# A change to a kernel

A Trainium2 kernel in raw Bass. Each change is traced through the code before it is run; then its result is given, and at the end why.

## The inputs

From the reference program:

~~~python
D_MODEL = 1024
BATCH = 1
SEQ = 512
DEPTH = 1
N_META = 16
ATTN_HEADS = 4
ATTN_HEAD_DIM = 64
ATTN_VALUE_DIM = 2 * ATTN_HEAD_DIM
ATTN_WIDTH = ATTN_HEADS * ATTN_VALUE_DIM
CONV_WIDTH = D_MODEL - ATTN_WIDTH
CONV_K = 3
MIX_WIDTH = ATTN_WIDTH + CONV_WIDTH
IN_PROJ_WIDTH = 3 * ATTN_WIDTH + 3 * CONV_WIDTH
N_EXPERTS = 16
EC_CAPACITY_FACTOR = 2
D_FF_EXPERT = 2 * D_MODEL
ROPE_THETA = 10000.0
Q_BLOCK = 128
NORM_EPS = 1e-6
DEPTH_2 = 2
CHUNK = 64
N_MEM = 256
N_A_LAYERS = DEPTH_2 // 2
N_B_LAYERS = DEPTH_2 - N_A_LAYERS
EPS = 1e-6
M_HEADS = 4
M_HEAD_DIM = D_MODEL // M_HEADS
M_WIDTH = M_HEADS * M_HEAD_DIM
CONV_W = 4
B_HEADS = 8
QK_NOPE = 128
QK_ROPE = 64
QK_HEAD = QK_NOPE + QK_ROPE
V_HEAD = 128
B_WIDTH = B_HEADS * V_HEAD
Q_LORA = 384
KV_LORA = 256
MEM_HEADS = 4
MEM_HEAD_DIM = 128
MEM_WIDTH = MEM_HEADS * MEM_HEAD_DIM
A_IN = 2 * M_WIDTH + 3 * M_WIDTH + 2 * M_HEADS + 2 * MEM_WIDTH
B_IN = Q_LORA + B_WIDTH + 2 * MEM_WIDTH
A_MIX = M_WIDTH + MEM_WIDTH
def setup_inputs(seed=0):
    out = dict(first_inputs(seed))
    for name, value in second_inputs(seed + 1).items():
        if name != "x":
            out[name + "_2"] = value
    return out
def setup_inputs(seed=0):
    import zlib
    import numpy as np
    out = dict(_drawn_inputs(seed))
    spreads = {}
    factors = {'lambda_q1': 8.0,
     'attn_subln_g': 4.578,
     'ffn_norm_g': 4.658,
     'a_norm_2': 6.581,
     'a_conv_b_2': 64.0,
     'a_ig_bias_2': 200.0,
     'a_h_norm_2': 8.0,
     'b_norm_2': 8.0,
     'b_q_lat_norm_2': 8.0,
     'b_q_gain_2': 8.0,
     'kv_norm_2': 8.0,
     'kv_lat_norm_2': 8.0,
     'k_gain_2': 8.0,
     'mem_norm_2': 8.0,
     'mem_q_gain_2': 8.0,
     'mem_k_gain_2': 8.0}
    for name, (base, spread) in spreads.items():
        noise = np.random.default_rng([zlib.crc32(name.encode()), seed]).standard_normal(out[name].shape)
        drawn = base * np.exp(spread * noise) if base else spread * noise
        out[name] = __import__('jax').numpy.asarray(drawn.astype(out[name].dtype))
    for name, factor in factors.items():
        out[name] = (out[name] * factor).astype(out[name].dtype)
    return out
~~~

## The kernel

This version passes the check below. Parts that the changes do not touch are left out, as marked.

~~~python
from contextlib import ExitStack
import numpy as np
import concourse.bass as bass
from concourse import mybir
F32 = mybir.dt.float32
F32R = mybir.dt.float32r
U32 = mybir.dt.uint32
ALU = mybir.AluOpType
ACT = mybir.ActivationFunctionType
AX = mybir.AxisListType
P = 128
D = 1024
KD = D // P
META = 16
SEQ = 512
L1 = META + SEQ
TILES1 = [(i * P, min(P, L1 - i * P)) for i in range(-(-L1 // P))]
TILES2 = [(i * P, P) for i in range(SEQ // P)]
# ... lines 19 to 21 left out
AH, AV = 4, 128
# ... lines 23 to 25 left out
FH = FF // 2
ROUNDS = -(-CAP // 8)
MEM = 256
MH, MDH = 4, 256
MW = MH * MDH
MEMH, MEMD = 4, 128
# ... lines 32 to 46 left out
def fixed_tables():
# ... lines 48 to 57 left out
    after = (i[:, None] > i[None, :])
# ... lines 59 to 68 left out
class Steps:
    def __init__(self, sem):
        self.sem, self.count = sem, 0
    def on(self, engine):
        def step(ins):
            self.count += 1
            ins.then_inc(self.sem, 1)
            engine.wait_ge(self.sem, self.count)
        return step
class Machine:
    def __init__(self, nc, ctx, dram):
        self.nc, self.ctx, self.dram = nc, ctx, dram
        self.stage, self.stage_sems, self.cooling = 0, [], []
# ... lines 82 to 85 left out
        self.ring = self.at("ring", [P, NSLOT, SLOT], self.ring_at)
        self.low_ring = self.ring_at + 6 * SLOT * 4
# ... lines 88 to 95 left out
        self.after = self.masks[:, 3 * P:4 * P]
# ... lines 97 to 104 left out
        self.gate_bias = self.keep("gate_bias", [P, 2 * MH])
        self.arena = self.keep_end
        self.dve_steps = Steps(self.lasting("dve_step"))
# ... lines 108 to 114 stand in the diff
        self.experts_sent = 0
        self.expert_loaded = [self.lasting(f"expert_loaded{i}") for i in range(NPIECE)]
    def lasting(self, name):
        return self.ctx.enter_context(self.nc.semaphore(name))
    def sem(self, name):
        s = self.nc.alloc_semaphore(name)
        self.stage_sems.append(s)
        return s
    def close(self):
        for s in self.cooling:
            self.nc.release_semaphore(s)
        for s in self.stage_sems:
            self.nc.gpsimd.sem_clear(s)
        self.cooling, self.stage_sems = self.stage_sems, []
        self.stage += 1
    def at(self, name, shape, offset, dt=F32):
# ... lines 131 to 149 left out
    def block_view(self, n):
        _, k, cols = self.blocks[n]
        flat = self.ring[:, 3 * (n % 2):3 * (n % 2) + 3, :].rearrange("p a b -> p (a b)")
        return flat[:, 0:k * cols].rearrange("p (k c) -> p k c", k=k)
    def send_blocks(self, sp, upto):
        while self.sent < min(upto, len(self.blocks)):
            n = self.sent
# ... lines 157 to 165 stand in the diff
            half = 1 if j < 8 else 0
            i = j if j < 8 else j - 12
            w = w_up if i % 2 else w_gate
            src = w[0, e, 2 * P * (i // 2):2 * P * (i // 2 + 1), half * FH:(half + 1) * FH]
        else:
            half = 0 if j < 12 else 1
            i = j - 8 if j < 12 else j - 20
            src = w_down[0, e, half * FH + 2 * P * i:half * FH + 2 * P * (i + 1), :]
        if len(src.shape) == 3:
            src = src.rearrange("o (k p) c -> p (o k) c", p=P)
        else:
            src = src.rearrange("(k p) c -> p k c", p=P)
        sp.dma_start(self.pieces[:, slot, :].rearrange("p (k c) -> p k c", k=2), src).then_inc(
# ... lines 179 to 186 left out
def wait_counted(engine, sem, value, passed):
    engine.wait_ge(sem, value)
    engine.sem_inc(passed, 1)
def spread(ap, n):
    p, k = ap.shape
    return ap.unsqueeze(2).to_broadcast([p, k, n])
class Unit:
    def __init__(self, job, u, engine, bank):
# ... lines 195 to 202 stand in the diff
        self.low = m.sem(f"{name}_low")
        self.used = m.sem(f"{name}_used")
        self.ready = m.sem(f"{name}_ready")
        self.out = {"act": m.sem(f"{name}_act_took"), "dve": m.sem(f"{name}_dve_took")}
        self.steps, self.units, self.first_unit = [], [], []
        count, n_ready, ring, last_in = {"act": 0, "dve": 0}, 0, 0, {}
        for j, job in enumerate(jobs):
            _, k, cols = self.block(j)
            n_units = self.main_units(j)
            self.first_unit.append(len(self.units))
# ... lines 213 to 219 stand in the diff
                unit.count = count[unit.engine]
                unit.before = last_in.get(unit.bank)
                last_in[unit.bank] = unit
                assert unit.before is None or unit.before.place <= s0 + self.ns - 1, name
                if unit is new[-1]:
# ... lines 225 to 233 left out
    def block(self, j):
        return self.m.blocks[self.first + j]
    def count_blocks(self):
        last = 0
# ... lines 238 to 241 left out
    def place_splits(self, slots):
        tokens = max(self.tokens(job) for job in self.jobs)
        self.w_split = [self.m.at(f"{self.name}_w{i}", [P, 2, 512], at, F32R) for i, at in enumerate(slots)]
# ... lines 245 to 252 left out
    def wait_low(self, pe, s):
        pe.wait_ge(self.low, self.low_count(s + 1))
    @staticmethod
    def tokens(job):
        return 512 if "split" in job else job["act"].shape[2]
    def main_units(self, j):
        job = self.jobs[j]
        if job["kind"] == "features":
            return -(-self.block(j)[2] // P)
        return len(job["tiles"])
    def psum(self, unit):
        bank = self.m.ps[:, unit.bank, :]
        job = self.jobs[unit.job]
        if job["kind"] == "features":
            return bank[0:min(P, self.block(unit.job)[2]), 0:self.tokens(job)]
        return bank[0:job["tiles"][unit.u][1], 0:self.block(unit.job)[2]]
# ... lines 269 to 274 stand in the diff
            if key in self.jobs[j]:
                return self.jobs[j][key](k)
        return self.a_split[s % self.ns]
    def multiply(self, pe, unit, w, a, first, last):
        job, u = self.jobs[unit.job], unit.u
        cols = self.block(unit.job)[2]
        for i, (x, y) in enumerate(((0, 0), (0, 1), (1, 0))):
            if job["kind"] == "features":
                lhs, rhs = w[:, x, u * P:min((u + 1) * P, cols)], a[:, y, 0:self.tokens(job)]
            else:
                t0, rows = job["tiles"][u]
# ... lines 286 to 312 stand in the diff
        weights = (self.m.block_view(self.first + j)[:, k, :], self.w_split[s % self.ns][:, :, 0:cols])
        if "split" in self.jobs[j]:
            return (weights,)
        tokens = self.tokens(self.jobs[j])
# ... lines 317 to 323 stand in the diff
        for wait in self.jobs[j].get("ready", {}).get(k, ()):
            act.wait_ge(*wait)
        gain = self.jobs[j].get("gain")
        for i, (x, parts) in enumerate(self.operands(s)):
            scale = self.m.col(gain, k) if gain and i == 0 else 1.0
            self.m.nc.scalar.activation(parts[:, 0, :], x, ACT.Copy, scale=scale).then_inc(self.high, 1)
    def lows(self, dve, s):
        j, k = self.steps[s]
        gain = self.jobs[j].get("gain")
        for i, (x, parts) in enumerate(self.operands(s)):
            dve.wait_ge(self.high, self.high_count(s) + i + 1)
            if gain and i == 0:
                ins = self.m.nc.vector.scalar_tensor_tensor(
                    out=parts[:, 1, :], in0=x, scalar=self.m.col(gain, k), in1=parts[:, 0, :].bitcast(F32),
                    op0=ALU.mult, op1=ALU.subtract)
            else:
                ins = self.m.nc.vector.tensor_tensor(parts[:, 1, :], x, parts[:, 0, :].bitcast(F32), ALU.subtract)
            ins.then_inc(self.low, 1)
    def take(self, engine, unit):
        engine.wait_ge(*unit.done)
        ins = self.jobs[unit.job]["take"](None, unit.u, self.psum(unit))
        if ins is None:
# ... lines 346 to 354 stand in the diff
                else:
                    self.lows(engine, s)
            for unit in self.units:
                if unit.place == s and unit.engine == which:
                    self.take(engine, unit)
            for work in (after or {}).get(s, []):
                work()
    def send(self, sp, ahead=2):
        self.m.send_blocks(sp, self.first + len(self.jobs) + ahead)
    def stage(self, ahead=2, tail=None, pe_work=None, act_work=None, dve_work=None, pool_work=None, head=None):
# ... lines 365 to 385 left out
class PairGemm(SplitGemm):
    def place_splits(self, slots):
        self.w_split = [self.m.at(f"{self.name}_w{i}", [P, 2, 256], at, F32R) for i, at in enumerate(slots)]
    @staticmethod
    def tokens(job):
        return L1
    def main_units(self, j):
        return 2 if self.jobs[j]["kind"] == "features" else -(-len(TILES1) // 2)
    def psum(self, unit):
# ... lines 395 to 397 left out
        tiles = TILES1[2 * unit.u:2 * unit.u + 2]
        return pair[0:tiles[0][1], 0:len(tiles), 0:256]
    def multiply(self, pe, unit, w, a, first, last):
        psum, u = self.psum(unit), unit.u
        for i, (x, y) in enumerate(((0, 0), (0, 1), (1, 0))):
            for b in range(psum.shape[1]):
                if self.jobs[unit.job]["kind"] == "features":
                    lhs, rhs = w[:, x, u * P:(u + 1) * P], a[:, y, b * HALF1:(b + 1) * HALF1]
                else:
                    t0, rows = TILES1[2 * u + b]
                    lhs, rhs = a[:, x, t0:t0 + rows], w[:, y, :]
                ins = pe.matmul(psum[:, b, :], lhs, rhs, start=(first and i == 0), stop=(last and i == 2))
        return ins
class FeatureGemm:
    def __init__(self, m, name, kept, takes, pair, slots):
        self.m, self.kept, self.takes = m, kept, takes
        self.ns, self.n_steps = len(slots), 2 * len(takes)
        self.psum = m.ps[:, pair:pair + 2, 0:HALF1]
        self.w_split = [m.at(f"{name}_w{i}", [P, 2, 4, P], at, F32R) for i, at in enumerate(slots)]
        self.high, self.low = m.sem(f"{name}_high"), m.sem(f"{name}_low")
        self.used, self.took = m.sem(f"{name}_used"), m.sem(f"{name}_took")
        self.units = []
        while len(self.units) < len(takes):
            self.units += [(m.taken, c) for c in range(0, m.blocks[m.taken][2], P)]
            m.block_free[m.taken] = (m.stage, self.low, 2 * len(self.units))
            m.taken += 1
    def weights(self, s):
        u, a = divmod(s, 2)
        block, c = self.units[u]
        return self.m.block_view(block)[:, 4 * a:4 * a + 4, c:c + P]
    def high_of(self, act, s):
        if s % 2 == 0 and self.units[s // 2][1] == 0:
            self.m.wait_block(act, self.units[s // 2][0])
        if s >= self.ns:
            act.wait_ge(self.used, s - self.ns + 1)
        self.m.nc.scalar.activation(self.w_split[s % self.ns][:, 0], self.weights(s), ACT.Copy).then_inc(self.high, 1)
# ... lines 434 to 437 left out
    def multiply(self, pe, s):
# ... lines 439 to 450 left out
    def take(self, dve, u):
        dve.wait_ge(self.used, 2 * u + 2)
        self.takes[u](self.psum).then_inc(self.took, 1)
# ... lines 454 to 463 left out
def first_layer_stage(m, tok, hn, qk, v, raw, turns, rot_work, kept, slots, late_slots, mixed, names, at, start_at, scales_at):
# ... lines 465 to 467 left out
    scale = 64.0 ** -0.5
    tok_junk = m.area("n1_junk", [P, D], start_at)
    stage = m.area("gain_rows", [P, 2, P], start_at + 4096)
# ... lines 471 to 484 left out
    tokens = [m.sem(f"tokens{t}_loaded") for t in range(nt)]
# ... lines 486 to 488 left out
    for name, src in names:
# ... lines 490 to 497 left out
    def take_qk(n0, scale=1.0):
# ... lines 499 to 514 left out
    jobs = [dict(kind=kind, act=hn, engine=engine, take=take, early=True) for kind, engine, take in takes]
    jobs[0]["ready"] = {0: [(n1["evicted"], 2 * nt - 1)], 4: [(n1["evicted"], 2 * nt)]}
    for j, job in enumerate(jobs):
# ... lines 518 to 527 left out
    units = [(h, t) for h in range(AH) for t in range(len(TILES1))]
# ... lines 529 to 544 left out
    with nc.Block() as block:
# ... lines 546 to 661 left out
        def _(act):
# ... lines 663 to 686 left out
            def squares():
                act.wait_ge(n1["cleared"], 1)
                nc.scalar.activation(tok_ss[:, 1, 0:1], m.eps[:], ACT.Sqrt)
                for i, t in enumerate(order):
                    n = TILES1[t][1]
                    act.wait_ge(tokens[t], came[t])
                    nc.scalar.activation(tok_junk[0:n, :], tok[0:n, t, :], ACT.Square, scale=D ** -0.5,
                                         accum_out=tok_ss[0:n, 0, t:t + 1]).then_inc(n1["squared"], 1)
                    act.wait_ge(n1["squared"], i + 1)
# ... lines 696 to 722 left out
        def _(dve):
# ... lines 724 to 743 left out
            def squares(u):
                h, t = units[u]
                n = TILES1[t][1]
                dve.wait_ge(s["o_ready"], u + 1)
                nc.vector.tensor_tensor_reduce(
                    out=junk[0:n, :], in0=o[0:n, t, h, :], in1=o[0:n, t, h, :], scale=1.0 / AV, scalar=0.0,
                    op0=ALU.mult, op1=ALU.add,
                    accum_out=ss[0:n, 0, t * AH + h:t * AH + h + 1]).then_inc(s["squared"], 1)
                dve.wait_ge(s["squared"], u + 1)
# ... lines 753 to 758 left out
            def take_tokens():
# ... lines 760 to 763 left out
                for t in order:
                    t0, n = TILES1[t]
                    for half in range(2):
                        dve.wait_ge(n1["turned"], u + 1)
                        bank = ps[:, u % 4, :].rearrange("p (k c) -> p k c", k=4)[:, :, 0:n]
# ... lines 769 to 807 left out
            nc.vector.memset(stage[:], 0.0).then_inc(n1["cleared"], 1)
# ... lines 809 to 811 left out
            after = {3: [invert], 8: [take_scales], 11: [take_gains], 18: [sum_lambda], 24: [take_lambda]}
# ... lines 813 to 836 left out
            for t, (t0, n) in enumerate(TILES1):
                dve.wait_ge(s["o_turned"], t + 1)
                bank = ps[:, t % 4, :].rearrange("p (k c) -> p k c", k=4)[:, :, 0:n]
# ... lines 840 to 842 left out
        def _(pool):
            step = m.pool_steps.on(pool)
            p = nc.gpsimd
            pool.wait_ge(tokens[order[-1]], came[order[-1]])
            for i, name in enumerate(("lambda_q1", "lambda_k1", "lambda_q2", "lambda_k2")):
                pool.dma_start(lq[:, i, :], dram[name].to_broadcast([P, 64])).then_inc(wide, 16)
            for i, src in enumerate((dram["b_q_gain_2"], dram["k_gain_2"].unsqueeze(0))):
                pool.dma_start(m.gpe[:, i, :], src[:, NOPE:].to_broadcast([P, ROPE])).then_inc(wide, 16)
# ... lines 851 to 856 left out
            def queries(u):
                h, t = units[u]
                t0, n = TILES1[t]
                if u >= 3:
                    pool.wait_ge(s["scored"], 2 * (u - 2))
                for i in range(2):
                    d = slice(64 * i, 64 * i + 64)
                    p.tensor_copy(qz[d, u % 3, i, 0:n], qk[d, h, t0:t0 + n]).then_inc(s["q_ready"], 1)
                    pool.wait_ge(s["q_ready"], 2 * u + i + 2)
            work = iter(())
            for u in range(nu):
                queries(u)
                if u in chunks:
# ... lines 870 to 873 left out
                    work = convolution(m, raw, mixed, shifted[:], c)
                for _, ins in zip(range(2), work):
# ... lines 876 to 890 stand in the diff
        self.pool_low = m.sem(f"{name}_pool_low")
        super().__init__(m, name, jobs, slots, banks=banks)
    def place_splits(self, slots):
        self.w_split = [self.m.at(f"{self.name}_w{i}", [P, 2, 512], at, F32R) for i, at in enumerate(slots)]
    def block(self, j):
        return (None, KD, 512)
# ... lines 897 to 908 left out
    def wait_low(self, pe, s):
        pe.wait_ge(*self.low_done(s))
    def high_of(self, act, s):
# ... lines 912 to 914 left out
        elif k == 0:
            self.m.wait_block(act, self.first + j)
        if s >= self.ns:
            act.wait_ge(self.used, s - self.ns + 1)
        self.m.nc.scalar.activation(self.w_split[s % self.ns][:, 0, :], self.weights(s), ACT.Copy).then_inc(self.high, 1)
# ... lines 920 to 931 left out
class MemoryKeys:
    def __init__(self, m, name, layer, rows, keys, banks, at):
        self.m, self.layer, self.rows, self.keys, self.banks = m, layer, rows, keys, banks
        self.ss = m.area(f"{name}_ss", [P, 3, 2, MEMH], at)
        self.junk = m.area(f"{name}_junk", [P, MEMD], at + 96)
        self.squared, self.root = m.sem(f"{name}_squared"), m.sem(f"{name}_root")
        self.inverse, self.scaled = m.sem(f"{name}_inverse"), m.sem(f"{name}_scaled")
        self.turned, self.ready = m.sem(f"{name}_turned"), m.sem(f"{name}_ready")
    def head(self, t, h):
# ... lines 941 to 949 left out
    def squares(self, act):
        for n in range(2 * MEMH):
            self.square(act, n)
        self.take_root(act)
# ... lines 954 to 956 left out
    def scale(self, act, first=0, count=2 * MEMH):
        act.wait_ge(self.inverse, 1)
        for n in range(first, first + count):
            t, h = n % 2, n // 2
            self.m.nc.scalar.activation(self.head(t, h), self.head(t, h), ACT.Copy,
                                        scale=self.ss[:, 2, t, h:h + 1]).then_inc(self.scaled, 1)
# ... lines 963 to 970 left out
    def take(self, act):
        act.wait_ge(self.turned, 2)
        for pair in range(2):
            self.m.nc.scalar.activation(self.keys[:, 2 * pair:2 * pair + 2, :].rearrange("p h t -> p (h t)"),
                                        self.m.ps[:, self.banks[pair], :], ACT.Copy,
                                        scale=self.m.col("mem_k", self.layer)).then_inc(self.ready, 1)
def memory_rows(m, mem_x, mem_split, at):
# ... lines 978 to 1000 left out
    def on_scalar(act):
        def squares():
            act.wait_ge(loaded, 16)
            for t in range(2):
                nc.scalar.activation(junk[:], mem_x[:, t, :], ACT.Square, scale=D ** -0.5,
                                     accum_out=ss[:, 0, t:t + 1]).then_inc(squared, 1)
                act.wait_ge(squared, t + 1)
            nc.scalar.activation(ss[:, 1, :], ss[:, 0, :], ACT.Sqrt, bias=m.eps[:, 0:1]).then_inc(root, 1)
        def scale():
            act.wait_ge(inverse, 1)
            for t in range(2):
                nc.scalar.activation(mem_x[:, t, :], mem_x[:, t, :], ACT.Copy, scale=ss[:, 2, t:t + 1]).then_inc(scaled, 1)
        def highs(pair):
            act.wait_ge(turned, pair + 1)
            for k in range(2):
                nc.scalar.activation(mem_split[:, 2 * pair + k, 0, :], ps[:, 7, k * MEM:(k + 1) * MEM], ACT.Copy,
                                     scale=m.col("mem_norm", 2 * pair + k)).then_inc(high, 1)
        work = {4: [squares], 6: [scale]}
# ... lines 1019 to 1021 left out
    def on_vector(dve):
# ... lines 1023 to 1025 left out
        def lows(pair):
            dve.wait_ge(high, 2 * pair + 2)
            for k in range(2):
                f = 2 * pair + k
                nc.vector.scalar_tensor_tensor(
                    out=mem_split[:, f, 1, :], in0=ps[:, 7, k * MEM:(k + 1) * MEM], scalar=m.col("mem_norm", f),
                    in1=mem_split[:, f, 0, :].bitcast(F32), op0=ALU.mult, op1=ALU.subtract).then_inc(low, 1)
        work = {5: [invert]}
        for pair in range(4):
            work.setdefault(FIRST + 3 + 2 * pair, []).append(lambda pair=pair: lows(pair))
        return work
    return load, on_tensor, on_scalar, on_vector
# ... lines 1038 to 1044 stand in the diff
    nc, ps = m.nc, m.ps
    nt = len(TILES1)
    last = TILES1[-1][1]
# ... lines 1048 to 1051 left out
    at = small + 416 + 4 * SETS * L1
# ... lines 1053 to 1059 left out
    sent = m.area("router_sent", [1, 4], at + 1120)
# ... lines 1061 to 1065 left out
    s = {name: m.sem("router_" + name) for name in names.split()}
    resid_stored, stored = m.sem("resid_stored"), m.sem("xhat_stored")
    def take(dst):
        def f(step, u, psum):
            if dst is mk_rows:
                nc.scalar.wait_ge(resid_stored, 16 * nt)
                nc.scalar.wait_ge(s["normed"], nt)
            return nc.scalar.activation(dst[:, u, :], psum, ACT.Copy)
        return f
    jobs = [dict(kind="tokens", act=None, split=lambda k: mem_split[:, k], tiles=TILES2[:2], engine="act", take=take(dst),
                 early=True) for dst in (mk_rows, mv)]
    g = KeptGemm(m, "mem0", jobs, slots, banks=4, dve_steps=())
    NS, n_steps = g.ns, len(g.steps)
    AHEAD = 3
    with nc.Block() as block:
# ... lines 1081 to 1091 left out
        def _(pool):
# ... lines 1093 to 1098 left out
            nc.gpsimd.memset(sent[:], 0).then_inc(s["gather_sent"], 1)
# ... lines 1100 to 1164 left out
        def _(dve):
# ... lines 1166 to 1168 left out
            for u in range(2 * nt):
# ... lines 1170 to 1172 left out
                bank = ps[:, 4 + u % 3, :].rearrange("p (k c) -> p k c", k=4)[:, :, 0:n]
# ... lines 1174 to 1225 left out
class FinalWork:
    def __init__(self, m, x, gained, r, hn, mem_split, mk_rows, mv, weights, grow, numbers, y_split, hot, row, junks, at,
                 slots, used, keys):
        self.keys = keys
        self.m, self.x, self.gained, self.r, self.hn, self.grow, self.numbers = m, x, gained, r, hn, grow, numbers
        self.y_split, self.hot, self.row, self.junks, self.used = y_split, hot, row, junks, used
# ... lines 1232 to 1236 left out
        def take(dst):
            return lambda step, u, psum: m.nc.scalar.activation(dst[:, u, :], psum, ACT.Copy)
        jobs = [dict(kind="tokens", act=None, split=lambda k: mem_split[:, k], tiles=TILES2[:2], engine="act",
                     take=take(dst), early=True) for dst in (mk_rows, mv)]
# ... lines 1241 to 1274 left out
        work = {1: [lambda: place(0), lambda: place(1)], 2: [lambda: place(2)], 4: [lambda: place(3)]}
        work[0] = [lambda: self.keys.turn(pe)]
        work[7] = [lambda: pe.wait_ge(self.keys.ready, 2)]
# ... lines 1278 to 1283 left out
        count = 0
# ... lines 1285 to 1321 left out
        for unit in g.units:
# ... lines 1323 to 1347 left out
            nc.vector.tensor_tensor(self.gained[:, t, :], self.x[:, t, :], self.grow[:], ALU.mult).then_inc(s["gained"], 1)
# ... lines 1349 to 1371 left out
def experts_stage(m, at, memory, final, rows_in, xg, mk):
    nc, ps = m.nc, m.ps
    PIECES = 24
# ... lines 1375 to 1388 left out
    used = m.sem("ex_pieces_used")
# ... lines 1390 to 1443 left out
            def products(n, e, banks, parts, k0, start, stop):
                pe.wait_ge(low_done, e * PIECES + (n + 1))
                w = [x[:, n % NSPLIT, :].rearrange("p (k c) -> p k c", k=2) for x in (m.high, m.low_part)]
                for k in range(2):
                    for a, b in ((0, 0), (0, 1), (1, 0)):
                        for c in range(2):
                            ins = pe.matmul(ps[0:CAP, banks + c, :], parts[a][:, k0 + k, :],
                                            w[b][:, k, c * 512:(c + 1) * 512],
                                            start=start and k == 0 and a == b == 0,
                                            stop=stop and k == 1 and a == 1)
                ins.then_inc(used, 1)
# ... lines 1455 to 1655 left out
def attention_stage(m, name, units, at, blocks_ahead=0):
# ... lines 1657 to 1660 left out
    scored = m.sem(f"{name}_scored")
    maxed = m.sem(f"{name}_maxed")
    exped = m.sem(f"{name}_exped")
    ready = m.sem(f"{name}_ready")
# ... lines 1665 to 1669 left out
    with nc.Block() as block:
# ... lines 1671 to 1707 left out
        def _(dve):
            step = m.dve_steps.on(dve)
            def head(u):
                w = units[u]["width"]
                dve.wait_ge(scored, u + 1)
# ... lines 1713 to 1716 left out
            def norm(u):
# ... lines 1718 to 1721 left out
                nc.vector.tensor_scalar(p, p, st[:, u % 4, 2:3], None, ALU.mult).then_inc(ready, 1)
            def take(u):
                dve.wait_ge(summed, u + 1)
                y = units[u]["y"]
                nc.vector.tensor_tensor(y, ps[:, 5 + u % 2, 0:P], y, ALU.mult).then_inc(taken, 1)
# ... lines 1727 to 1755 left out
class PackGemm(SplitGemm):
    def place_splits(self, slots):
        self.w_split = [self.m.at(f"{self.name}_w{i}", [P, 2, 256], at, F32R) for i, at in enumerate(slots)]
    @staticmethod
    def tokens(job):
# ... lines 1761 to 1763 left out
    def main_units(self, j):
        if self.jobs[j]["kind"] == "features":
            return -(-self.block(j)[2] // P)
        return -(-4 // self.per_bank(j))
    def psum(self, unit):
        bank = self.m.ps[:, unit.bank, :]
# ... lines 1770 to 1772 left out
        tiles = min(per, 4 - per * unit.u)
        return bank[:, 0:tiles * cols].rearrange("p (t c) -> p t c", t=tiles)
    def multiply(self, pe, unit, w, a, first, last):
# ... lines 1776 to 1782 left out
        for b in range(psum.shape[1]):
            t0 = (per * u + b) * P
            for i, (x, y) in enumerate(((0, 0), (0, 1), (1, 0))):
                ins = pe.matmul(psum[:, b, :], a[:, x, t0:t0 + P], w[:, y, 0:cols],
# ... lines 1787 to 1793 stand in the diff
    low = lambda name, shape, offset, dt=F32: m.at(name, shape, m.low_ring + offset, dt)
    halves = [m.at(f"hn2_split{i}", [P, 4, 2, SEQ], m.ring_at + (4 - 3 * i) * SLOT * 4, F32R) for i in range(2)]
    kept = lambda k: halves[k // 4][:, k % 4]
# ... lines 1797 to 1830 left out
    s = {name: m.sem("ml_" + name) for name in names.split()}
    def take_gates(step, u, psum):
        return nc.scalar.activation(gates[:], psum, ACT.Copy)
    def take_tokens(dst, c0):
        def f(step, u, psum):
            n, cols = psum.shape[1:]
            if dst is v:
                nc.scalar.wait_ge(s["x_ready"], 4)
# ... lines 1839 to 1853 left out
    def take_o(n0):
        def f(step, u, psum):
            n = n0 + u
            if n >= 2:
                nc.scalar.wait_ge(s["opened"], n - 1)
# ... lines 1859 to 1863 left out
        return dict(kind=kind, act=hn, engine="act", take=take, early=True, spread=1)
    jobs = [job("features", take_gates), job("tokens", take_tokens(mq, 0)), job("tokens", take_tokens(mq, 2 * P))]
    jobs += [job("features", take_silu(f0)) for f0 in (8, 10)]
    jobs += [job("features", take_qk(2 * i)) for i in range(8)]
    jobs += [job("tokens", take_tokens(v, 256 * i)) for i in range(4)]
    for i in range(4):
        jobs += [job("features", take_silu(2 * i)), job("features", take_o(2 * i))]
    MQ, MZ, QK, V, Z = 2, 3, 5, 13, 17
    for j, each in enumerate(jobs):
# ... lines 1873 to 1879 stand in the diff
        return g.units[g.first_unit[j] + u].place
    def taken(j):
        last = g.units[g.first_unit[j] + g.main_units(j) - 1]
        return g.out[last.engine], last.count
    def add(work, at, f):
        work.setdefault(at, []).append(f)
    units = [(h, t) for h in range(MH) for t in range(4)]
# ... lines 1887 to 1892 left out
    mq_at = place(MQ) + 1
    with nc.Block() as block:
# ... lines 1895 to 1904 stand in the diff
                if h == 0:
                    pe.wait_ge(s["mq_scaled"], 1)
                    pe.wait_ge(s["reach_ready"], 1)
                for t in range(4):
                    ins = pe.transpose(ps[:, 3 + h, t * P:(t + 1) * P], mq[:, t, h * P:(h + 1) * P], m.ident)
# ... lines 1910 to 1925 left out
            def decays(h):
# ... lines 1927 to 1931 left out
                if h >= 3:
                    pe.wait_ge(s["y_taken"], 2 * (h - 2))
# ... lines 1934 to 1938 left out
            def scores(u):
# ... lines 1940 to 1942 left out
                else:
                    pe.wait_ge(s["p_ready"], u)
# ... lines 1945 to 1949 left out
                ins.then_inc(s["scored"], 1)
            def turn(u):
                pe.wait_ge(s["p_ready"], u + 1)
# ... lines 1953 to 1959 left out
            def values(u):
                h, t = units[u]
                pe.wait_ge(s["pt_ready"], u + 1)
                if u == 0:
                    pe.wait_ge(s["ma_taken"], 16)
# ... lines 1965 to 1971 left out
            def turn_h(h):
                pe.wait_ge(s["scaled"], h + 1)
                pe.wait_ge(s["exped"], 4 * min(h + 3, MH))
                if h:
                    pe.wait_ge(s["y_taken"], 2 * h)
# ... lines 1977 to 1995 left out
            def answer(u):
                h = u // 4
                pe.wait_ge(s["ma_pt_ready"], u + 1)
                if u:
                    pe.wait_ge(s["ma_taken"], u)
# ... lines 2001 to 2016 left out
            for u, (h, t) in enumerate(units):
                add(work, begin(h, t), lambda u=u: scores(u))
# ... lines 2019 to 2024 stand in the diff
                act.wait_ge(s["conv_done"], n + 1)
                nc.scalar.activation(qk[:, n, :], acc[:, n % 2, :], ACT.Silu,
# ... lines 2027 to 2033 left out
            def squares_mq():
                act.wait_ge(*taken(MQ))
                act.wait_ge(g.used, 8)
# ... lines 2037 to 2057 left out
            def exps(h, j):
                act.wait_ge(s["maxed"], h + 1)
                c = j * (j + 1) // 2
                if j == 0:
                    if h >= 2:
                        act.wait_ge(s["p_ready"], 4 * (h - 1))
# ... lines 2064 to 2099 left out
                for j in range(4):
                    add(work, prepare(h) + 5 + j, lambda h=h, j=j: exps(h, j))
                add(work, begin(h, 3) + 9, lambda h=h: root(h))
# ... lines 2103 to 2109 stand in the diff
            tt, ts, stt = nc.vector.tensor_tensor, nc.vector.tensor_scalar, nc.vector.scalar_tensor_tensor
            flat = lambda x: x.rearrange("p a b -> p (a b)")
            nc.vector.memset(raw[:, :, 0:3], 0.0).then_inc(s["padded"], 1)
# ... lines 2113 to 2154 left out
            def open_gate(n):
                dve.wait_ge(s["tanh_ready"], n + 1)
                dve.wait_ge(*taken(Z + 2 * (n // 2)))
                if opened_at(n) >= finish(n // 2) + 3:
                    dve.wait_ge(s["y_taken"], n + 1)
                stt(out=y[:, n, :], in0=to[:, n % 2, :], scalar=1.0, in1=y[:, n, :], op0=ALU.add,
                    op1=ALU.mult).then_inc(s["opened"], 1)
# ... lines 2162 to 2169 left out
            def ma_take(u):
# ... lines 2171 to 2175 left out
                tt(x, ps[:, 7, 0:P], x, ALU.mult).then_inc(s["ma_taken"], 1)
# ... lines 2177 to 2203 left out
            def weigh(u):
# ... lines 2205 to 2207 left out
                dve.wait_ge(s["scored"], u + 1)
                if u >= 2:
                    dve.wait_ge(s["turned"], u - 1)
                stt(out=p[:, u % 2, 0:w], in0=ps[:, 5, 0:w], scalar=QS,
                    in1=e[:, h % 2, c:c + t + 1, :].rearrange("p i c -> p (i c)"), op0=ALU.mult, op1=ALU.mult,
                    accum_out=sums[:, h % 2, t:t + 1]).then_inc(s["p_ready"], 1)
            def squares(u):
                h, t = units[u]
                dve.wait_ge(s["h_ready"], u + 1)
                x = ht[:, h % 2, t, :]
                nc.vector.tensor_tensor_reduce(
                    out=junk[:], in0=x, in1=x, scale=1.0 / MDH, scalar=0.0, op0=ALU.mult, op1=ALU.add,
                    accum_out=ss[:, h % 2, t:t + 1]).then_inc(s["squared"], 1)
                dve.wait_ge(s["squared"], u + 1)
            def variance(h):
                d = den[:, h % 2]
                dve.wait_ge(s["p_ready"], 4 * (h + 1))
# ... lines 2225 to 2237 left out
            def take_h(h):
                for f in range(2):
                    n = 2 * h + f
                    dve.wait_ge(s["h_turned"], n + 1)
                    if opened_at(n) < finish(h) + 3:
                        dve.wait_ge(s["opened"], n + 1)
                    stt(out=y[:, n, :], in0=ps[:, 3 + f, :], scalar=m.col("a_h_norm", n), in1=y[:, n, :],
                        op0=ALU.mult, op1=ALU.mult).then_inc(s["y_taken"], 1)
# ... lines 2246 to 2265 left out
            for n in range(MW // P):
                add(work, opened_at(n), lambda n=n: open_gate(n))
            for u, (h, t) in enumerate(units):
# ... lines 2269 to 2275 stand in the diff
                nc.gpsimd.tensor_scalar(x[:, t, :], gained[:, t, :], r[:, 1, 1, t:t + 1], None,
                                        ALU.mult).then_inc(s["x_ready"], 1)
            pool.wait_ge(s["mq_inverse"], 1)
            heads = mq[:].rearrange("p t (g w) -> p t g w", g=MEMH)
            nc.gpsimd.tensor_tensor(heads, heads, ms[:, 2].unsqueeze(3).to_broadcast([P, 4, MEMH, MEMD]),
                                    ALU.mult).then_inc(s["mq_scaled"], 1)
def latent_stage(m, x, xt, kt, kpt, qt, qpt, v, y, mqt, slots):
# ... lines 2283 to 2290 left out
    mq = m.area("mq3", [P, 4, MEMH, MEMD], 65536)
# ... lines 2292 to 2307 left out
    at = 106496
# ... lines 2309 to 2343 left out
    def engine(name):
# ... lines 2345 to 2357 left out
    def take_kv(c, name):
        def f(step, u, psum):
            if u == 0 and c >= 2:
                engine(name).wait_ge(k_turned, c - 1)
# ... lines 2362 to 2374 left out
        return dict(kind=kind, act=act, tiles=TILES2, engine=name, take=take, early=True, **more)
    kv_engine = ["act", "dve", "act", "dve"]
    both = lambda n: [(r["act_took"], n), (r["dve_took"], n)]
    jobs = [job("tokens", xt, "act", take_lat, gain="kv_norm", ready={0: both(2), 4: both(4)}),
            job("tokens", xt, "act", take_ql, gain="b_norm")]
# ... lines 2380 to 2388 left out
    def taken(j):
        last = g.units[g.first_unit[j] + g.main_units(j) - 1]
        return g.out[last.engine], last.count
    def used_after(j):
        return g.used, sum(1 for i, _ in g.steps if i <= j)
    def add(work, s, f):
        work.setdefault(s, []).append(f)
# ... lines 2396 to 2712 left out
            def scale(x, r):
                return tt(x, x, r.unsqueeze(3).to_broadcast(list(x.shape)), ALU.mult)
# ... lines 2715 to 2730 left out
def two_blocks(nc, dram):
    with ExitStack() as ctx:
# ... lines 2733 to 2789 left out
        hn = m.area("hn1", [P, KD, L1], 20480)
        qk = m.area("qk1", [P, KD, L1], 20480 + feat)
        v = m.area("v1", [P, len(TILES1), AH * AV], 20480 + 2 * feat)
        at = 20480 + 2 * feat + 10240
        raw = m.area("raw1", [P, 12, L1], at)
        turns = m.area("turns1", [P, 2, L1], at + 48 * L1)
        work = at + 56 * L1
# ... lines 2797 to 2818 left out
        out_stage(m, "out1", hn, h, TILES1, spare, banks=7, beside=(*beside, last_chunk), head=load_early,
                  ready={AH + 3: [(convolved, 1)]})
        m.close()
        mk = [m.area(f"mk{l}", [P, MEMH, MEM], 16384 + 8192 * l) for l in range(2)]
        mv = [m.area(f"mv{l}", [P, 2, 512], 20480 + 8192 * l) for l in range(2)]
# ... lines 2824 to 2840 left out
        gained = m.area("fin_gained", [P, 4, D], 32768)
        roots = m.area("fin_roots", [P, 3, 2, 4], 108576)
        hn = m.low("hn2", [P, KD, SEQ], 0)
        mk_rows = m.area("mk_rows1", [P, 2, MEMH * MEMD], 24576)
        experts_stage(m, 62464, memory, (x, gained, roots, hn, mem_split, mk_rows, mv[1],
                                         [(memory[i], m.memory_loaded[i], 16) for i in range(2)], grow, numbers),
                      rows_in, xg, (mk_rows0, mk[0]))
        m.close()
        qk = m.low("qk2", [P, 16, SEQ], 16384)
        v = m.area("v2", [P, 4, MW], 32768)
# ... lines 2851 to 2862 stand in the diff
        mqt = m.area("mqt3", [P, MEMH, SEQ], 16384)
        v = m.area("v3", [P, 4, BH, NOPE], 32768)
        y = m.area("y3", [P, 12, SEQ], 49152)
# ... lines 2866 to 2869 left out
        units = memory_units(mqt, mk[1], mv[1], y)
# ... lines 2871 to 2895 left out
def kernel(**inputs):
# ... lines 2897 to 2905 left out
    for name, a in given.items():
        arrays[f"in_{name}"] = a
        dram[name] = nc.dram_tensor(f"in_{name}", a.shape, _mybir.dt.from_np(a.dtype), kind="ExternalInput").ap()
    dram["out"] = nc.dram_tensor("out_0", (1, SEQ, D), _mybir.dt.float32, kind="ExternalOutput").ap()
# ... lines 2910 to 2912 left out
~~~

## The check

Each version is built for the chip and then run in the instruction-level simulator with its race detector on. The run must end, and the outputs must be finite and agree with the reference within bounds. A version can fail by a data race, a semaphore race, a deadlock, NaN or inf, wrong values, a read of memory that it has not written, or a refusal by the build. The simulator fills memory that was never written with NaN and refuses most reads of bytes that still belong to an earlier tile.

## Change 1, to the kernel above

~~~diff
--- before.py
+++ after.py
@@ -108,7 +108,8 @@
         self.act_steps = Steps(self.lasting("act_step"))
         self.pool_steps = Steps(self.lasting("pool_step"))
         self.block_loaded = [self.lasting("block_loaded0"), self.lasting("block_loaded1")]
-        self.block_free = {}
+        self.block_free, self.first_sent = {}, {}
+        self.first_loaded = self.lasting("first_loaded")
         self.sent = 0
         self.taken = 0
         self.blocks = []
@@ -157,9 +158,16 @@
             src, k, cols = self.blocks[n]
             if n >= 2 and self.block_free[n - 2][0] == self.stage:
                 sp.wait_ge(*self.block_free[n - 2][1:])
-            sp.dma_start(self.block_view(n), src.rearrange("(k p) c -> p k c", p=P)).then_inc(
+            k0 = self.first_sent.get(n, 0)
+            sp.dma_start(self.block_view(n)[:, k0:], src[k0 * P:].rearrange("(k p) c -> p k c", p=P)).then_inc(
                 self.block_loaded[n % 2], 16)
             self.sent += 1
+    def send_first(self, sp, k0):
+        n = self.sent
+        self.first_sent[n] = k0
+        sp.wait_ge(*self.block_free[n - 2][1:])
+        sp.dma_start(self.block_view(n)[:, 0:k0], self.blocks[n][0][0:k0 * P].rearrange("(k p) c -> p k c", p=P)).then_inc(
+            self.first_loaded, 16)
     def expert_load(self, sp, j, e, slot):
         w_gate, w_up, w_down = self.dram["w_gate"], self.dram["w_up"], self.dram["w_down"]
         if j < 8 or 12 <= j < 20:
@@ -195,8 +203,10 @@
         self.job, self.u, self.engine, self.bank = job, u, engine, bank
         self.count = self.done = self.place = self.before = None
 class SplitGemm:
-    def __init__(self, m, name, jobs, slots, banks=8):
+    def __init__(self, m, name, jobs, slots, banks=8, bank_order=None, bank_waits=None):
         self.m, self.name, self.jobs, self.banks = m, name, jobs, banks
+        self.bank_waits = bank_waits or {}
+        bank_order = bank_order or range(banks)
         self.first, self.ns = m.taken, len(slots)
         self.place_splits(slots)
         self.high = m.sem(f"{name}_high")
@@ -213,7 +223,7 @@
             s0 = len(self.steps)
             self.steps += [(j, i) for i in range(k)]
             early = 2 if job.get("early") else 1
-            new = [Unit(j, u, job["engine"], (ring + u) % banks) for u in range(n_units)]
+            new = [Unit(j, u, job["engine"], bank_order[(ring + u) % banks]) for u in range(n_units)]
             ring += n_units
             for unit in new:
                 count[unit.engine] += 1
@@ -269,6 +279,9 @@
     def wait_bank(self, pe, unit):
         if unit.before is not None:
             pe.wait_ge(self.out[unit.before.engine], unit.before.count)
+            return
+        for wait in self.bank_waits.get(unit.bank, ()):
+            pe.wait_ge(*wait)
     def split_of(self, s):
         j, k = self.steps[s]
         for key in ("split", "keep"):
@@ -286,27 +299,24 @@
                 lhs, rhs = a[:, x, t0:t0 + rows], w[:, y, 0:cols]
             ins = pe.matmul(self.psum(unit), lhs, rhs, start=(first and i == 0), stop=(last and i == 2))
         return ins
-    def products(self, pe, after=None):
-        m, s = self.m, 0
-        for j, job in enumerate(self.jobs):
-            k_tiles = self.block(j)[1]
-            n_units = self.main_units(j)
-            if "split_ready" in job:
+    def products(self, pe, after=None, start=0, stop=None):
+        for s in range(start, len(self.steps) if stop is None else stop):
+            j, k = self.steps[s]
+            job, n_units, k_tiles = self.jobs[j], self.main_units(j), self.block(j)[1]
+            if k == 0 and "split_ready" in job:
                 pe.wait_ge(*job["split_ready"])
-            for k in range(k_tiles):
-                w, a = self.w_split[s % self.ns], self.split_of(s)
-                self.wait_low(pe, s)
-                for u in range(n_units):
-                    unit = self.units[self.first_unit[j] + u]
-                    if k == 0:
-                        self.wait_bank(pe, unit)
-                    ins = self.multiply(pe, unit, w, a, k == 0, k == k_tiles - 1)
-                    if k == k_tiles - 1 and u < n_units - 1:
-                        ins.then_inc(self.ready, 1)
-                ins.then_inc(self.used, 1)
-                for work in (after or {}).get(s, []):
-                    work()
-                s += 1
+            w, a = self.w_split[s % self.ns], self.split_of(s)
+            self.wait_low(pe, s)
+            for u in range(n_units):
+                unit = self.units[self.first_unit[j] + u]
+                if k == 0:
+                    self.wait_bank(pe, unit)
+                ins = self.multiply(pe, unit, w, a, k == 0, k == k_tiles - 1)
+                if k == k_tiles - 1 and u < n_units - 1:
+                    ins.then_inc(self.ready, 1)
+            ins.then_inc(self.used, 1)
+            for work in (after or {}).get(s, []):
+                work()
     def operands(self, s):
         j, k = self.steps[s]
         cols = self.block(j)[2]
@@ -317,7 +327,10 @@
         return (weights, (self.jobs[j]["act"][:, k, 0:tokens], self.split_of(s)[:, :, 0:tokens]))
     def highs(self, act, s):
         j, k = self.steps[s]
-        if k == 0:
+        k0 = self.m.first_sent.get(self.first + j, 0)
+        if k == 0 and k0:
+            act.wait_ge(self.m.first_loaded, 16)
+        if k == k0:
             self.m.wait_block(act, self.first + j)
         if s >= self.ns:
             act.wait_ge(self.used, s - self.ns + 1)
@@ -346,9 +359,9 @@
             engine.sem_inc(self.out[unit.engine], 1)
         else:
             ins.then_inc(self.out[unit.engine], 1)
-    def split(self, which, engine, after=None):
+    def split(self, which, engine, after=None, start=0):
         last = max(len(self.steps) - 1, self.units[-1].place, max(after) if after else 0)
-        for s in range(last + 1):
+        for s in range(start, last + 1):
             if s < len(self.steps):
                 if which == "act":
                     self.highs(engine, s)
@@ -876,15 +889,17 @@
                     step(ins)
             for ins in work:
                 step(ins)
-def out_stage(m, name, mixed, x, tiles, slots, ahead=2, tail=None, banks=8, beside=(None, None, None), head=None,
-              ready=None):
+def out_gemm(m, name, mixed, x, tiles, slots, ready=None, **banks):
     def take(c):
         def f(step, u, psum):
             to = x[0:tiles[u][1], u, c * 512:(c + 1) * 512]
             return m.nc.vector.tensor_tensor(to, psum, to, ALU.add)
         return f
-    SplitGemm(m, name, [dict(kind="tokens", act=mixed, tiles=tiles, engine="dve", take=take(c), ready=ready or {})
-                        for c in range(2)], slots, banks=banks).stage(ahead, tail, *beside, head=head)
+    return SplitGemm(m, name, [dict(kind="tokens", act=mixed, tiles=tiles, engine="dve", take=take(c), ready=ready or {})
+                               for c in range(2)], slots, **banks)
+def out_stage(m, name, mixed, x, tiles, slots, ahead=2, tail=None, banks=8, beside=(None, None, None), head=None,
+              ready=None):
+    out_gemm(m, name, mixed, x, tiles, slots, ready, banks=banks).stage(ahead, tail, *beside, head=head)
 class KeptGemm(SplitGemm):
     def __init__(self, m, name, jobs, slots, banks, dve_steps, weights=None):
         self.dve_steps, self.given = dve_steps, weights
@@ -1038,7 +1053,7 @@
 def memory_keys(m, rows, keys, at):
     k = MemoryKeys(m, "mk1", 1, rows, keys, (6, 7), at)
     on_tensor = lambda pe: {12: [lambda: k.turn(pe)]}
-    on_scalar = lambda act: {2: [lambda: k.squares(act)], 9: [lambda: k.scale(act)], 16: [lambda: k.take(act)]}
+    on_scalar = lambda act: {4: [lambda: k.squares(act)], 9: [lambda: k.scale(act)], 16: [lambda: k.take(act)]}
     on_vector = lambda dve: {7: [lambda: k.invert(dve)]}
     return on_tensor, on_scalar, on_vector
 def router_stage(m, h, w, w_loaded, mem_split, mk_rows, mv, ht, normed, small, slots, first_rows, xg):
@@ -1787,7 +1802,7 @@
                                 start=(first and i == 0 and b == 0),
                                 stop=(last and i == 2 and b == psum.shape[1] - 1))
         return ins
-def mixing_stage(m, hn, qk, v, y, mq, mk, mv, x, gained, r, at):
+def mixing_stage(m, hn, qk, v, y, mq, mk, mv, x, gained, r, at, out_slots, beside):
     nc, ps = m.nc, m.ps
     NQK = 2 * MW // P
     QS = MDH ** -0.5
@@ -1873,7 +1888,16 @@
         each["split" if j else "keep"] = kept
     work_at = m.arena + at - 24640
     g = PackGemm(m, "in2", jobs, [work_at + 2048 * i for i in range(4)], banks=3)
-    NS = g.ns
+    NS, END = g.ns, len(g.steps)
+    last_banks = [unit.bank for unit in g.units[-3:]]
+    bank_waits = {unit.bank: [(g.out["act"], unit.count)] for unit in g.units[-3:]}
+    bank_waits.update({3: [(s["y_taken"], 8)], 4: [(s["y_taken"], 8)], 5: [(s["p_ready"], 16)]})
+    ready = {n: [(s["opened"], n + 1), (s["y_taken"], n + 1)] for n in range(8)}
+    ready[0].append((s["scored"], 16))
+    ready[8] = [(s["ma_taken"], 16)]
+    out = out_gemm(m, "out2", y, x, TILES2, out_slots, ready, banks=6, bank_order=[5, 4, 3] + last_banks,
+                   bank_waits=bank_waits)
+    out_on_tensor, out_on_scalar, out_on_vector = beside
     def first_step(j):
         return sum(m.blocks[g.first + i][1] for i in range(j))
     def place(j, u=0):
@@ -1895,10 +1919,12 @@
         @block.sync
         def _(sp):
             g.send(sp, ahead=0)
-            sp.wait_ge(g.used, len(g.steps) - 4)
+            m.send_first(sp, 4)
+            sp.wait_ge(g.used, END - 4)
             g.send(sp, ahead=1)
-            sp.wait_ge(g.used, len(g.steps))
+            sp.wait_ge(g.used, END)
             g.send(sp, ahead=2)
+            out.send(sp)
         @block.tensor
         def _(pe):
             def turn_mq(h):
@@ -2019,6 +2045,7 @@
                 add(work, begin(h, t) + 2, lambda u=u: turn(u))
                 add(work, begin(h, t) + 4, lambda u=u: values(u))
             g.products(pe, work)
+            out.products(pe, out_on_tensor(pe))
         @block.scalar
         def _(act):
             def silu(n):
@@ -2103,7 +2130,10 @@
             for u, (h, t) in enumerate(units):
                 add(work, begin(h, t) + 5, lambda u=u: take_turned(u))
                 add(work, begin(h, t) + 7, lambda u=u: take_values(u))
+            for i in range(out.ns):
+                add(work, END + i, lambda i=i: out.highs(act, i))
             g.split("act", act, work)
+            out.split("act", act, out_on_scalar(act), out.ns)
         @block.vector
         def _(dve):
             step = m.dve_steps.on(dve)
@@ -2269,7 +2299,11 @@
                 add(work, begin(h, t) + 3, lambda u=u: weigh(u))
             for u, (h, t) in enumerate(units):
                 work.setdefault(begin(h, t) + 8, []).insert(0, lambda u=u: squares(u))
+            for i in range(out.ns):
+                add(work, END + i, lambda i=i: out.lows(dve, i))
             g.split("dve", dve, work)
+            dve.wait_ge(s["x_ready"], 4)
+            out.split("dve", dve, out_on_vector(dve), out.ns)
         @block.gpsimd
         def _(pool):
             for t in range(4):
@@ -2851,12 +2885,10 @@
         y = m.area("y2", [P, 12, SEQ], 49152)
         mq = m.area("mq2", [P, 4, MEMH * MEMD], 73728)
         work = 81920
-        mixing_stage(m, hn, qk, v, y, mq, mk[0], mv[0], x, gained, roots, work)
+        mixing_stage(m, hn, qk, v, y, mq, mk[0], mv[0], x, gained, roots, work,
+                     [m.low_ring + 16384 + 8192 * i for i in range(3)], memory_keys(m, mk_rows, mk[1], 32768))
         m.close()
         work_slots = [m.arena + 81920 + 8192 * i for i in range(3)]
-        out_stage(m, "out2", y, x, TILES2, work_slots, banks=6,
-                  beside=memory_keys(m, mk_rows, mk[1], 81920 + 24576))
-        m.close()
         xt = m.low("xt", [P, KD, SEQ], 0)
         kt = m.low("kt3", [P, BH, SEQ], 16384)
         qt = m.low("qt3", [P, BH, SEQ], 32768)
~~~

### Trace

1. The diff, hunk by hunk.
 - `Machine`: adds `first_sent` and a lasting semaphore `first_loaded`.
 - `send_blocks` / `send_first`: a block may arrive in two DMAs, k-tiles 0..k0-1 on `first_loaded` and the rest on `block_loaded[n % 2]`.
 - `SplitGemm`/`Unit`: `bank_order` and `bank_waits`; `wait_bank` uses the latter when no earlier unit held the bank.
 - `products`: flattened over steps, with `start`/`stop`.
 - `highs`: waits `first_loaded` at k 0 and the block at k0. `split`: gains `start`.
 - `out_gemm` is factored out of `out_stage`; `memory_keys` moves its squares from step 2 to step 4.
 - `mixing_stage`: builds `out`, sends its weights, and runs its products, highs, lows and takes after those of `g`.
 - `two_blocks`: the out2 stage and its `m.close()` go; the splits go to low ring +16384, the key scratch to arena +32768.

2. Ring bytes. `halves` are [P,4,2,512] of 4 bytes, 16 KiB each, at slots 4 and 1; the printed placement matches SLOT = 2048 elements, 8 KiB. A block has three slots, starting at slot 0 or 3. A `g` block is at most 8*256*4 = 8 KiB, so it stays in slot 0 or 3. An out block has 12 k-tiles of 512 columns, 24 KiB. `send_first(sp, 4)` writes 4*512*4 = 8192 bytes, exactly the first slot. Can that overwrite live data? It waits `self.block_free[n - 2][1:]`, the entry for the last block in that slot. The halves are in the other slots. This holds.

3. Is `n` in `send_first` really the out block? There are 1+2+2+8+4+8 = 25 jobs. `g.send(sp, ahead=0)` sends to `g.first + 25`, which is `out.first`, so `self.sent` is `out.first`. The rest follows after `sp.wait_ge(g.used, END - 4)`, when k 0..3 of the last job, the readers of `halves[0]`, are done. That suits a block based on slot 3, as the old waits assumed. The next block waits END, when `halves[1]` is free. The parity is unaltered by the change.

4. Load semaphores. `first_loaded` receives a single DMA's 16, and `highs` waits 16, the full count that the Trainium skill page on DMA asks for. `block_loaded[n % 2]` still gets one 16 per block. For step 0 `k0` is 4: ACT waits `first_loaded`; at k = 4 it waits the block. DVE reads a weight only after `self.high`. For the second out job `k0` is 0, hence wait at k 0. `first_sent` is written in the sync function, which stands before the scalar one. `out.send` then sends two later blocks behind `block_free` of out's own blocks, with the same stage number.

5. Flattened `products`. Step s takes `(j, k)` from `steps`; the `split_ready` wait moves to k == 0 and precedes the low wait as before. `used` rises once per step and `ready` once per unit except the last. Callers without `start` see the same sequence.

6. Out splits over `qk2`. `qk2` spans low +16384..49152. Three 8192-byte slots end at +40960, covering q/k chunks 0..11. Could a score still be reading? `ready[0].append((s["scored"], 16))`, and `highs` performs the ready waits before its first activation. `scored` rises once per unit and there are 16 units, so every printed PE reader is complete. DVE writes the low half after `high`.

7. Reads of `y`. For k = 0..7 the waits are `opened` and `y_taken` at n+1, covering both in-place multiplies whichever is last. For k = 8 the wait is `ma_taken` 16, with k 9..11 behind it on ACT. DVE's read of `y` follows through `high`. No unfinished `y` tile is split.

8. Banks. Out has 8 units over six banks: job 0 takes 5, 4, 3, L0; job 1 takes L1, L2, then 5 and 4 again with `before` set. Bank 5: `weigh` reads `ps[:, 5, 0:w]`, 16 units, and increments `p_ready`; the wait is 16. Banks 3 and 4: `take_h` reads `ps[:, 3 + f, :]`; the wait is `y_taken` 8, and `turn_h` already waited for `exped`. L0..L2 wait for the ACT take of the last three `g` units, distinct since `banks=3`. The Trainium skill's PSUM page counts a same-bank access by two engines as a collision; these waits separate them.

9. Banks 6 and 7 under `k.turn` at out step 12. The removed barrier between the two stages no longer orders them. Bank 7's `ma_take` on DVE is waited for by ACT at out step 8 (`ma_taken`, 16), and ACT's `scale` comes at step 9, so a turn after the keys' scaling is behind it. PE itself also needs step 8's split. Bank 6's consumers are in left-out lines; if they are ACT takes, they precede `scale` on ACT's FIFO queue.

10. Key scratch at 32768: 96 bytes of `ss` and 512 of junk, inside `v2` (32768..49152). The writer is ACT `squares` at step 4, after `g.split` and its `take_values` for unit 15, which consumes the product that reads `v`. `gained` shared these bytes, but v's take waits `x_ready` 4. The new key 4 matters: `out.split` starts at `out.ns` = 3, so the old key 2 would never have run. Keys 4, 9, 16 and 7 are all at or above 3; PE's key 12 runs from step 0.

11. Can the engines block one another at END? ACT at END waits scored 16, `opened` 1 and `y_taken` 1; at END+2 it needs `y_taken` 3, head 1. All PE work is keyed below END, and score 15 needs only earlier weighing. ACT work for head 3 that lies after END is delayed by these waits, but none of them needs head 3's output. DVE at END+i waits high i+1 scaled by two operands, which ACT can produce. PE's out step 0 needs `y_taken` 8; `take_h(3)` lies inside DVE's `g.split`. ACT's `out.split` needs `used` 1 only from step 3. No cycle is visible.

12. `x`. DVE's out takes add into `x`, which the pool writes. `dve.wait_ge(s["x_ready"], 4)` comes before `out.split`, and no take occurs in out steps 0..2. The removed barrier's duty is taken over.

13. Other capacity: the stage now holds the semaphores of out2 and mk1 too, about a dozen; the total lies in left-out lines. Both matmul operands stay F32R in SBUF and PSUM outputs one 512-column bank, so no operand changes kind.

14. Forecast: a pass. The riskiest access is the out split written over `qk2` while PE might still score; `ready[0].append((s["scored"], 16))` closes it. Remaining doubt lies in the left-out bank 6 takes and the step placements, where a missing order would show as a data race.

Verdict before the run: it passes the check (chance of passing: 80 in 100).

### Result

The version passed the check. It also gave the right result on a Trainium2 chip.

## Why change 1 passed

A near version deadlocked:

~~~text
DeadlockException: Deadlock detected!
simulate(): machine quiescent with 64 timeline(s) still parked — deadlock:
  core 0 I-11073: parked on SemWait { wait: SyncWait { sync_type: semaphore, id: 127, ant_name: Some("mk1_root"), wait_mode: sem_ge_imm, wait_value: Some(1), wait_reg: None }, receive_overhead_ns: 7 }
  core 0 I-11176: parked on SemWait { wait: SyncWait { sync_type: semaphore, id: 96, ant_name: Some("barrier_Pool_Activation_PE_DVE_SP_gather"), wait_mode: sem_ge_imm, wait_value: Some(4), wait_reg: None }, receive_overhead_ns: 8 }
[cut]
~~~

From that version to this one:

~~~diff
--- before.py
+++ after.py
@@ -1054,5 +1054,5 @@
     k = MemoryKeys(m, "mk1", 1, rows, keys, (6, 7), at)
     on_tensor = lambda pe: {12: [lambda: k.turn(pe)]}
-    on_scalar = lambda act: {2: [lambda: k.squares(act)], 9: [lambda: k.scale(act)], 16: [lambda: k.take(act)]}
+    on_scalar = lambda act: {4: [lambda: k.squares(act)], 9: [lambda: k.scale(act)], 16: [lambda: k.take(act)]}
     on_vector = lambda dve: {7: [lambda: k.invert(dve)]}
     return on_tensor, on_scalar, on_vector
~~~

The rule comes from the code: `split` runs a callback only if its key is reached by `for s in range(start, last + 1)`. ACT enters out2 with `out.split("act", act, out_on_scalar(act), out.ns)`. The new call passes three slots, `[m.low_ring + 16384 + 8192 * i for i in range(3)]`, so `ns` is 3 and the loop begins at 3. Steps 0 to 2 were already issued at `END + i`. Hence `4: [lambda: k.squares(act)]` is reached, as are 9 and 16.

The near version differs only in keying the squares at 2. That key lies below 3, so `squares`, and the `self.take_root(act)` in it, is never issued. Its message shows a wait on `mk1_root` for 1. The parked instruction is likely the wait in DVE's `7: [lambda: k.invert(dve)]`, whose body is not printed. Other timelines stayed parked, one at a barrier gather. In the kernel before the change key 2 was safe, because `split` looped from 0.

The other risk is the out2 splits over `qk2`, low ring 16384 to 49152. The three slots end at 40960, over chunks 0 to 11. `ready[0].append((s["scored"], 16))` holds ACT's first write until all 16 score units have completed. A run without that wait: not run.

The trace in hindsight. Step 10 decided it: it saw that a squares callback at key 2 would never run with a start of 3, which is what the near version's `mk1_root` wait shows.

Step 11 is false where it says of the waits at END "none of them needs head 3's output". `scored` 16 is unit 15, head 3, tile 3, and `pe.wait_ge(s["p_ready"], u)` makes it need 15 earlier weighings, three of them of head 3. The pass shows that the head 3 work this needs is reached.

Steps 9, 10, 11 and 13 rested partly on left-out lines: bank 6's readers, `take_values`, the placements, the semaphore total. The simulator pass settles those doubts for this build, and the stated chip result was right.

To carry over. When a loop that runs callbacks by step key gains a start above 0, check every key passed to it against that start: here a key below `out.ns` drops the callback, and a wait on its semaphore then never ends.
